# A change to a kernel

A Trainium2 kernel in raw Bass. Each change is traced through the code before it is run; then its result is given, and at the end why.

## The inputs

From the reference program:

~~~python
D_MODEL = 1024
BATCH = 1
SEQ = 512
DEPTH = 2
N_HEADS = D_MODEL // 128
HEAD_DIM = 64
ATTN_W = N_HEADS * 2 * HEAD_DIM
CONV_CH = D_MODEL
CONV_K = 31
D_FF = ((8 * D_MODEL // 3 + 255) // 256) * 256
NUM_BUCKETS = 32
MAX_DISTANCE = 128
Q_BLOCK = 128
N_BRANCH = 2
MIX_IN = 3 * ATTN_W + 2 * CONV_CH + N_BRANCH * D_MODEL
N_MOD = 9
EPS = 1e-6
kernel_name = "hybrid_diffattn_conformer_conv_macaron_adaln"
_drawn_inputs = setup_inputs
def setup_inputs(seed: int = 0) -> dict:
    key = jax.random.key(seed)
    ks = jax.random.split(key, 32)
    def nrm(k, shape, scale):
        return jax.random.normal(k, shape, jnp.float32) * scale
    def gain(k, shape):
        return 1.0 + 0.05 * jax.random.normal(k, shape, jnp.float32)
    L, D = DEPTH, D_MODEL
    return {
        "x": nrm(ks[0], (BATCH, SEQ, D), 1.0),
        "c": nrm(ks[1], (BATCH, D), 1.0),
        "ffn1_norm": gain(ks[2], (L, D)),
        "ffn1_w_in": nrm(ks[3], (L, D, 2 * D_FF), D ** -0.5),
        "ffn1_w_out": nrm(ks[4], (L, D_FF, D), D_FF ** -0.5),
        "mix_norm": gain(ks[5], (L, D)),
        "w_mix_in": nrm(ks[6], (L, D, MIX_IN), D ** -0.5),
        "lambda_q1": nrm(ks[7], (L, HEAD_DIM), 0.1),
        "lambda_k1": nrm(ks[8], (L, HEAD_DIM), 0.1),
        "lambda_q2": nrm(ks[9], (L, HEAD_DIM), 0.1),
        "lambda_k2": nrm(ks[10], (L, HEAD_DIM), 0.1),
        "subln_gain": gain(ks[11], (L, 2 * HEAD_DIM)),
        "w_attn_branch": nrm(ks[12], (L, ATTN_W, D), ATTN_W ** -0.5),
        "conv_dw": nrm(ks[13], (L, CONV_K, CONV_CH), CONV_K ** -0.5),
        "conv_dw_bias": nrm(ks[14], (L, CONV_CH), 0.02),
        "conv_ln_gain": gain(ks[15], (L, CONV_CH)),
        "conv_ln_bias": nrm(ks[16], (L, CONV_CH), 0.02),
        "w_conv_branch": nrm(ks[17], (L, CONV_CH, D), CONV_CH ** -0.5),
        "w_mix_out": nrm(ks[18], (L, D, D), D ** -0.5),
        "ffn2_norm": gain(ks[19], (L, D)),
        "ffn2_w_in": nrm(ks[20], (L, D, 2 * D_FF), D ** -0.5),
        "ffn2_w_out": nrm(ks[21], (L, D_FF, D), D_FF ** -0.5),
        "ada_w": nrm(ks[22], (L, D, N_MOD * D), 0.5 * D ** -0.5),
        "ada_b": nrm(ks[23], (L, N_MOD * D), 0.02),
        "rel_bias": nrm(ks[24], (N_HEADS, NUM_BUCKETS), 0.5),
        "final_norm": gain(ks[25], (D,)),
    }
def setup_inputs(seed=0):
    import zlib
    import numpy as np
    out = dict(_drawn_inputs(seed))
    spreads = {}
    factors = {'ffn1_norm': 5.051,
     'mix_norm': 4.316,
     'lambda_q1': 5.259,
     'lambda_k1': 59.56,
     'lambda_q2': 8.0,
     'lambda_k2': 8.0,
     'subln_gain': 6.356,
     'conv_dw_bias': 8.0,
     'conv_ln_gain': 6.245,
     'conv_ln_bias': 28.801,
     'ffn2_norm': 5.474}
    for name, (base, spread) in spreads.items():
        noise = np.random.default_rng([zlib.crc32(name.encode()), seed]).standard_normal(out[name].shape)
        drawn = base * np.exp(spread * noise) if base else spread * noise
        out[name] = __import__('jax').numpy.asarray(drawn.astype(out[name].dtype))
    for name, factor in factors.items():
        out[name] = (out[name] * factor).astype(out[name].dtype)
    return out
~~~

## The kernel

This version passes the check below. Parts that the changes do not touch are left out, as marked.

~~~python
import math
from contextlib import ExitStack
import numpy as np
import concourse.bass as bass
from concourse import mybir
from concourse.bass import ds
F32 = mybir.dt.float32
F32R = mybir.dt.float32r
ACT = mybir.ActivationFunctionType
AX = mybir.AxisListType
ALU = mybir.AluOpType
P = 128
D = 1024
TOK = 512
DEPTH = 2
HEADS = D // 128
HD = 64
CK = 31
PADL = CK - 1
FF = ((8 * D // 3 + 255) // 256) * 256
# ... lines 21 to 24 left out
KT = D // P
FT = FF // P
QB = TOK // P
# ... lines 28 to 81 left out
def build(nc, a, onehot, out):
    ctx = ExitStack()
    names = {}
    def sem(name):
        if name not in names:
            names[name] = ctx.enter_context(nc.semaphore(name))
        return names[name]
# ... lines 89 to 96 left out
    KB = 1024
    X = at("x_res", [P, KT, TOK], F32)
    h0 = place[0]
    HHI = at("h_hi", [P, KT, TOK], F32R)
# ... lines 101 to 103 left out
    raw = [at(f"w_raw{s}", [P, 8, P], F32) for s in range(2)]
    whi = [at(f"w_hi{s}", [P, 8, P], F32R) for s in range(2)]
    wlo = [at(f"w_lo{s}", [P, 8, P], F32R) for s in range(2)]
    SQ = at("squares", [P, TOK], F32)
# ... lines 108 to 110 left out
    T = [at(f"scaled{i}", [P, TOK], F32) for i in range(2)]
# ... lines 112 to 118 left out
    OT = at("o_t", [P, TOK], F32)
# ... lines 120 to 123 left out
    ident = at("ident", [P, P], F32)
# ... lines 125 to 134 left out
    SHP = at("shift_parts", [P, 3, KT, 2], F32R)
    wshift = at("w_shift", [P, 2], F32)
    CW = at("conv_taps", [P, DEPTH * HEADS, CK], F32)
# ... lines 138 to 154 left out
    AOHI = at("ao_hi", [P, KT, TOK], F32R, r0)
    AOLO = at("ao_lo", [P, KT, TOK], F32R, r0 + 16 * KB)
# ... lines 157 to 166 left out
    VT = at("v_t", [P, TOK], F32, ph + 4 * KB)
    V = at("v", [P, QB, P], F32, ph + 6 * KB)
    WT = at("weights_t", [P, QB, TOK], F32, ph + 8 * KB)
    GB = at("gate_b", [P, KT, TOK], F32, ph)
    CLO = at("conv_lo", [P, KT, TOK], F32R, ph + 16 * KB)
    PR = [[at(f"probs{par}_{m}", [P, (3 + par) * P], F32, ph + 16 * KB + par * 3 * KB + m * (3 + par) * 512)
# ... lines 173 to 178 left out
    ADA0 = at("ada_first", [P, KT, 2 * D], F32, r0)
    XS = at("x_rows", [P, QB, D], F32, r0 + 64 * KB)
    s0 = r0 + 80 * KB
    PV = [at(f"param_rows{l}", [P, P], F32, s0 + 512 * l) for l in range(DEPTH)]
# ... lines 183 to 188 left out
    ACC0 = at("ada_acc_first", [P, 2 * D], F32, raw_at)
    BR = at("bias_row", [P, TOK + P], F32, s0 + 12448)
    CWR = at("tap_rows", [P, DEPTH, D], F32, h0)
    YO = at("y_rows", [P, QB, D], F32, h0)
    yroot = at("y_root", [P, QB], F32)
    yrstd = at("y_rstd", [P, QB], F32)
    bank = [ctx.enter_context(nc.psum_tensor(f"bank{i}", [P, TOK], F32)) for i in range(8)]
    G = bank[0:2]
    S = bank[2:4]
    TP = bank[4:6]
    O = bank[6]
    AUX = bank[7]
# ... lines 201 to 206 left out
    AOHI2, AOLO2, CW2 = flat(AOHI), flat(AOLO), flat(CW)
    HHI2, HLO2 = flat(HHI), flat(HLO)
    BD = nc.dram_tensor("bias_rows", [HEADS + 1, P * (TOK + P)], F32, kind="Internal")
    w_in = [a["ffn1_w_in"].rearrange("l (k p) f -> p (l k) f", p=P), a["ffn2_w_in"].rearrange("l (k p) f -> p (l k) f", p=P)]
# ... lines 211 to 215 left out
    w_ada = a["ada_w"].rearrange("l (k p) f -> p (l k) f", p=P)
    def param_rows(l):
        r = 0
        for name, n in (("ffn1_norm", KT), ("mix_norm", KT), ("ffn2_norm", KT), ("conv_dw_bias", KT),
                        ("conv_ln_gain", KT), ("conv_ln_bias", KT), ("subln_gain", 1), ("ada_b", NMOD * KT)):
            yield r, n, a[name][l, :].rearrange("(r c) -> r c", c=P)
            r += n
        assert r == PC
    block = ctx.enter_context(nc.Block())
    w_raw = [sem(f"w_raw_in{s}") for s in range(2)]
    w_hi = [sem(f"w_hi_done{s}") for s in range(2)]
    w_lo = [sem(f"w_lo_done{s}") for s in range(2)]
    w_used = [sem(f"w_used{s}") for s in range(2)]
    acc_read = [sem(f"acc_read{b}") for b in range(2)]
    @block.sync
    def _(sp):
        def slab(pair, slot, src, n=8):
            sp.wait_ge(w_lo[slot], pair)
# ... lines 234 to 247 stand in the diff
                with sp.Fori(0, KT // 2) as i:
                    for m in range(6):
                        p = pair + PAIR0[f"ffn{w + 1}_out"] + i * 3 + m // 2
                        slab(p, m % 2, cols(w_out[w], l * FT + sum(OUTG[:m % 3]), OUTG[m % 3], i * (2 * P) + (m // 3) * P), OUTG[m % 3])
                if w == 1:
                    continue
                with sp.Fori(0, HEADS) as h:
                    for m in range(6):
                        slab(pair + PAIR0["mix"] + h * 3 + m // 2, m % 2, cols(w_mix, l * KT, 8, h * P + m * D))
                for name, wt, c0 in (("gb", w_mix, 6 * D), ("ab", w_ab, 0), ("brb", w_cb, 0), ("mo", w_mo, 0)):
# ... lines 258 to 267 stand in the diff
    def _(pool):
        pool.memset(ident[:, :], 0.0).then_inc(sem("ident0"), 1)
        pool.memset(invd[:, :], 1.0 / D).then_inc(sem("consts"), 1)
        pool.memset(eps[:, :], EPS).then_inc(sem("consts"), 1)
        pool.memset(minus_half[:, :], -0.5).then_inc(sem("minus_half"), 1)
# ... lines 273 to 282 stand in the diff
                    .then_inc(sem("lambda_in"), 16)
        pool.wait_ge(sem("minus_half"), 1)
        pool.wait_ge(sem("row_var"), 1)
        pool.tensor_tensor(row_rstd[:, :], row_var[:, :], minus_half[:, :].to_broadcast([P, QB]), ALU.pow)\
            .then_inc(sem("row_rstd"), 1)
        def ada_chunk(layer, m, seq):
            for k in range(KT):
# ... lines 290 to 293 left out
                pool.dma_start(ada_raw[k % 4][:, :], w_ada[:, ds(layer * KT + k, 1), ds(m * D, D)].rearrange("p o f -> p (o f)"))\
                    .then_inc(sem(f"ada_in{k % 4}"), 16)
        pool.wait_ge(sem("ada0_step"), 2 * KT)
        pool.wait_ge(sem("br_copied"), 2)
        for c in range(HEADS):
            src = BD[0, :]
            pool.dma_start(bass.AP(src.tensor, src.offset + c * (P // HEADS) * (TOK + P),
                                   [[P * (TOK + P), HEADS], [TOK + P, P // HEADS], [1, TOK + P]]), BR[:, :]).then_inc(sem("br_out"), 16)
# ... lines 302 to 304 left out
        for l in range(DEPTH):
            with pool.Fori(0, CHUNKS_IN[0]) as g:
                ada_chunk(l, g + 2, l * NMOD + g)
            with pool.Fori(0, CHUNKS_OUT) as g:
                ada_chunk(l, g + (2 + CHUNKS_IN[0]), l * NMOD + CHUNK_SEQ["ffn1_out"] + g)
            with pool.Fori(0, HEADS) as h:
# ... lines 311 to 313 left out
            if l + 1 < DEPTH:
                with pool.Fori(0, CHUNKS_IN[1]) as g:
# ... lines 316 to 320 left out
    def _(act):
        def w_hi_next(slot):
            act.wait_ge(w_raw[slot], 2 * 16)
            act.activation(whi_next[slot][:, :, :], raw[slot][:, :, :], ACT.Copy).then_inc(w_hi[slot], 1)
        def w_hi_part(pair, slot, n=8):
            act.wait_ge(w_raw[slot], (pair + 1) * 16)
            act.wait_ge(w_used[slot], pair)
            act.activation(whi[slot][:, 0:n, :], raw[slot][:, 0:n, :], ACT.Copy).then_inc(w_hi[slot], 1)
# ... lines 329 to 341 left out
        def norm_units(l, k, pair):
# ... lines 343 to 347 left out
            for j in range(KT):
# ... lines 349 to 352 left out
                if j in ENTRY_SPLITS and not first:
                    w_hi_part(pair + 1, ENTRY_SPLITS[j])
        def plain_hi(n, j):
            act.wait_ge(sem("ac_ready"), n + 1)
            act.activation(tile(HHI2, j), tile(X2, j), ACT.Copy, scale=AC[:, n % 3, ds(j, 1)]).then_inc(sem("plain_hi"), 1)
        def out_gain(j):
            if j >= 2:
                act.wait_ge(sem("yt_ready"), j - 1)
            act.activation(T[j % 2][:, :], X[:, j, :], ACT.Copy, scale=PT2[:, j:j + 1]).then_inc(sem("y_gained"), 1)
        def out_copy(j):
            act.wait_ge(sem("yt_ready"), j + 1)
            act.activation(YO[:, :, j * P:(j + 1) * P], TP[j % 2][:, :].rearrange("p (t c) -> p t c", c=P), ACT.Copy)\
# ... lines 365 to 369 left out
        act.dma_start(PV2[KT:2 * KT, :], a["c"][0, :].rearrange("(r c) -> r c", c=P)).then_inc(sem("rows2_in"), 16)
        act.dma_start(PV2[0:KT, :], a["final_norm"].rearrange("(r c) -> r c", c=P)).then_inc(sem("rows2_in"), 16)
        act.dma_start(TBR[0:HEADS, :], a["rel_bias"]).then_inc(sem("table_in"), 16)
        act.dma_start(OH[0:BUCKETS + 1, :], onehot).then_inc(sem("table_in"), 16)
        for l in range(DEPTH):
            for r0_, r1_ in ((0, 16), (16, CK)):
# ... lines 376 to 415 stand in the diff
            act.dma_start(BT[:, :], src).then_inc(sem("bt_in"), 16)
        for l in range(DEPTH):
            for w in range(2):
                n_in, n_out = f"ffn{w + 1}_in", f"ffn{w + 1}_out"
                norm_units(l, 2 * w, l * PAIRS + PAIR0[n_in])
                act.wait_ge(sem("first_gate"), l * 2 + w + 1)
                act.activation(T[0][:, :], F[1][:, :], ACT.Tanh, scale=0.5).then_inc(sem("g_tanh"), 1)
                w_hi_part(l * PAIRS + PAIR0[n_in] + 2, 0)
                act.wait_ge(sem("first_s"), l * 2 + w + 1)
                act.activation(SHI[:, 0, :], F[0][:, :], ACT.Copy).then_inc(sem("s_hi"), 1)
                def ffn_tile(i, split=True, gate=G[0]):
                    p = l * PAIRS + PAIR0[n_in] + i
                    u = l * USES + USE0[n_in] + i
                    if split:
                        w_hi_part(p + 1, 0)
                    act.wait_ge(acc_read[0], u)
                    act.activation(T[0][:, :], gate[:, :], ACT.Tanh, scale=0.5).then_inc(sem("g_tanh"), 1)
                    w_hi_part(p + 1, 1)
                    act.wait_ge(acc_read[1], u + 1)
                    act.activation(tile(SHI2, i), F[0][:, :], ACT.Copy).then_inc(sem("s_hi"), 1)
                ffn_tile(1, False, TP[0])
                with act.Fori(2, FT) as i:
# ... lines 438 to 446 left out
                def out_pair(i):
                    for m in range(6):
# ... lines 449 to 452 left out
                        if not (last and i == KT // 2 - 1 and m >= 4):
                            w_hi_part(l * PAIRS + PAIR0[n_out] + i * 3 + m // 2 + 1, m % 2,
                                      OUTG[(m + 2) % 3] if m < 4 else 8)
                        if m % 3 == 2 and not last:
                            plain_hi(l * 3 + 1 + 2 * w, i * 2 + m // 3)
# ... lines 458 to 474 left out
                def weights(i, hh):
                    act.wait_ge(sem("t_ready"), hh * 4 + (QB - i))
                    act.activation(WT[:, 0:i + 1, i * P:(i + 1) * P],
                                   TP[i % 2][:, 0:(i + 1) * P].rearrange("p (j t) -> p j t", t=P),
                                   ACT.Copy).then_inc(sem("wt_ready"), 1)
# ... lines 480 to 491 left out
                def head_hi(hh, hi):
                    act.wait_ge(sem("o_turned"), hh + 1)
                    act.activation(hi, AUX[:, :], ACT.Copy, scale=subg[:, ds(l, 1)]).then_inc(sem("ao_hi"), 1)
                def mix(h, first):
# ... lines 496 to 509 left out
                    if first:
                        act.wait_ge(sem("first_qk"), 2 * l + 2)
                        act.activation(QHI[:, :], F[1][:, :], ACT.Copy).then_inc(sem("qk_hi"), 1)
                        act.activation(KHI[:, :], SQ[:, :], ACT.Copy).then_inc(sem("qk_hi"), 1)
                    else:
                        weights(1, hh - 1)
                        w_hi_part(p + 1, 0)
                        act.activation(QHI[:, :], G[0][:, :], ACT.Copy, scale=-HD ** -0.5).then_inc(sem("qk_hi"), 1)
# ... lines 518 to 520 left out
                        act.activation(KHI[:, :], G[1][:, :], ACT.Copy).then_inc(sem("qk_hi"), 1)
                        head_scale(hh - 1)
                    w_hi_part(p + 2, 0)
                    act.activation(VT[:, :], G[0][:, :], ACT.Copy).then_inc(acc_read[0], 1)
# ... lines 525 to 529 left out
                    act.activation(T[1][:, :], G[1][:, :], ACT.Copy, scale=0.5).then_inc(acc_read[1], 1)
                    act.wait_ge(sem("vtp_ready"), hh + 1)
                    act.activation(V[:, :, :].rearrange("p j e -> p (j e)"), TP[0][:, :], ACT.Copy).then_inc(sem("v_ready"), 1)
# ... lines 533 to 538 left out
                    act.activation(F[1][:, :], G[0][:, :], ACT.Tanh, scale=0.5).then_inc(acc_read[0], 1)
# ... lines 540 to 545 left out
                    act.activation(tile(GA2, h), G[1][:, :], ACT.Tanh, scale=0.5).then_inc(acc_read[1], 1)
# ... lines 547 to 558 left out
                for j in range(KT):
# ... lines 560 to 563 left out
                    if j < KT // 2:
                        act.activation(GB[:, 2 * j, :], G[0][:, :], ACT.Tanh, scale=0.5).then_inc(acc_read[0], 1)
# ... lines 566 to 574 left out
                    if j < KT // 2:
                        act.activation(GB[:, 2 * j + 1, :], G[1][:, :], ACT.Tanh, scale=0.5).then_inc(acc_read[1], 1)
                    if j == 0:
                        head_scale(l * HEADS + HEADS - 1)
                    if j == LN_MEAN:
                        act.wait_ge(sem("aux_ready"), l * AUXN + AUX_MEAN + 1)
                        act.activation(F[1][:, :], AUX[:, :], ACT.Copy).then_inc(sem("aux_read"), 1)
                    conv_norm(j, 1)
                with act.Fori(0, KT // 2) as i:
                    for t in range(2):
                        w_hi_part(l * PAIRS + PAIR0["brb"] + i + 1, t)
                        act.wait_ge(sem("merged"), l * KT + i * 2 + (t + 1))
                        act.activation(tile(MHI2, i * 2 + t), F[t][:, :], ACT.Copy).then_inc(sem("m_hi"), 1)
# ... lines 588 to 595 left out
        for t in (2, 3):
            act.activation(YO[:, t, 0:D - P], YO[:, t, 0:D - P], ACT.Copy, scale=yrstd[:, t:t + 1]).then_inc(sem("y_scaled_act"), 1)
        act.wait_ge(sem("bt_in"), 16 * (DEPTH * HEADS + 1))
    @block.vector
    def _(dve):
# ... lines 601 to 616 left out
        def unit_scale(u, b, first, src):
            dve.wait_ge(sem("unit_hi"), u if first else u - 1)
            dve.tensor_tensor(T[b][:, :], src, RSTD[:, :], ALU.mult).then_inc(sem("unit_t"), 1)
        def unit_gain(u, b, first, src, gain):
            dve.wait_ge(sem("unit_lo"), u if first else u - 1)
            dve.scalar_tensor_tensor(out=T[b][:, :], in0=src, scalar=gain, in1=RSTD[:, :],
                                     op0=ALU.mult, op1=ALU.mult).then_inc(sem("unit_t"), 1)
# ... lines 624 to 643 left out
        def norm_units(l, k, pair, rows):
# ... lines 645 to 650 left out
            def read_bank(t):
                dve.wait_ge(w_used[t], pair + 1)
                dve.tensor_tensor((F[1], SQ)[t][:, :], G[t][:, :], RSTD[:, :], ALU.mult).then_inc(acc_read[t], 1)
# ... lines 654 to 691 left out
        def plain_lo(n, j):
            dve.wait_ge(sem("plain_hi"), n * KT + j + 1)
            dve.scalar_tensor_tensor(out=tile(HLO2, j), in0=tile(X2, j), scalar=AC[:, n % 3, ds(j, 1)],
                                     in1=tile(HHI2, j).bitcast(F32), op0=ALU.mult, op1=ALU.subtract).then_inc(sem("plain_lo"), 1)
        def update_x(pair, slot, bank_use, t, k, j):
            dve.wait_ge(w_used[slot], pair + 1)
            dve.scalar_tensor_tensor(out=tile(X2, j), in0=G[t][:, :], scalar=GC[:, k, ds(j, 1)], in1=tile(X2, j),
                                     op0=ALU.mult, op1=ALU.add).then_inc(acc_read[t], 1)
# ... lines 700 to 721 left out
        def first_parts(part, n):
            dve.wait_ge(sem("ada0_step"), (n + 1) * KT)
            dve.transpose(ACC[:, :], ACC0[:, part * D:(part + 1) * D]).then_inc(sem("first_turned"), 1)
            dve.wait_ge(sem("first_turned"), n + 1)
            dve.wait_ge(sem("scale0_summed"), n)
            dve.tensor_reduce(RED[:, :], ACC[:, :].rearrange("p (b r) -> p b r", r=32), AX.X, ALU.add)\
                .then_inc(sem("first_parts"), 1)
        def quarter_columns(c0):
            for q in range(4):
                quarter = slice(q * 32, (q + 1) * 32)
                ins = dve.tensor_tensor(MODC[quarter, c0:c0 + KT], O[quarter, q:D // 32:4],
                                        PT[quarter, PC_ADA + c0:PC_ADA + c0 + KT], ALU.add)
            return ins
        def chunk_columns(layer, hc, turn):
            dve.wait_ge(sem("mod_summed"), turn + 1)
            for q in range(4):
                quarter = slice(q * 32, (q + 1) * 32)
                ins = dve.tensor_tensor(MODC[quarter, ds(layer * (NMOD * KT) + hc * 4, KT)], O[quarter, q:D // 32:4],
                                        PT[quarter, ds(layer * PC + PC_ADA + hc * 4, KT)], ALU.add)
            ins.then_inc(sem("modc_ready"), 1)
        def scale_columns(l, k):
            return dve.scalar_tensor_tensor(out=AC[:, k, :], in0=MODC[:, ds(l * (NMOD * KT) + (3 * k + 1) * KT, KT)],
                                            scalar=1.0, in1=PT[:, ds(l * PC + PC_NORM[k], KT)], op0=ALU.add, op1=ALU.mult)
        def gate_columns(l, k):
            return dve.tensor_scalar(GC[:, k, :], MODC[:, ds(l * (NMOD * KT) + (3 * k + 2) * KT, KT)],
                                     0.5 if k == 1 else 0.25, None, ALU.mult)
# ... lines 748 to 751 left out
        dve.tensor_copy(PT2[:, :], O[:, 0:2 * KT]).then_inc(sem("pt_ready"), 1)
        dve.wait_ge(sem("consts"), 3)
        for q in range(4):
            quarter = slice(q * 32, (q + 1) * 32)
            ins = dve.tensor_copy(SELG[quarter, :].rearrange("r (q c) -> r q c", c=32),
                                  ident[quarter, q * 32:(q + 1) * 32].unsqueeze(1).to_broadcast([32, 4, 32]))
        ins.then_inc(sem("selg"), 1)
        def bias_table():
            dve.wait_ge(sem("tbp_ready"), 1)
            dve.tensor_scalar(TB[0:BUCKETS, :], TP[0][0:BUCKETS, 0:HEADS], -1.0, None, ALU.mult).then_inc(sem("tb_rows"), 1)
# ... lines 762 to 765 left out
        def first_step(part, name, k):
            acc, cut = ACC0[:, part * D:(part + 1) * D], slice(part * D, (part + 1) * D)
            dve.wait_ge(sem(f"ada0_{name}{k}"), 16)
            if k == 0:
                dve.tensor_scalar(acc, ADA0[:, 0, cut], CA[:, 0:1], None, ALU.mult).then_inc(sem("ada0_step"), 1)
                return
            dve.wait_ge(sem("ada0_step"), (1 - part) * KT + k)
            dve.scalar_tensor_tensor(out=acc, in0=ADA0[:, k, cut], scalar=CA[:, k:k + 1], in1=acc,
                                     op0=ALU.mult, op1=ALU.add).then_inc(sem("ada0_step"), 1)
# ... lines 775 to 781 stand in the diff
            dve.wait_ge(sem("ptp_ready"), l + 2)
            dve.tensor_copy(PT[:, l * PC:(l + 1) * PC], TP[l][:, 0:PC]).then_inc(sem("pt_ready"), 1)
        dve.wait_ge(sem("pt_ready"), 1 + DEPTH)
        dve.wait_ge(sem("scale0_summed"), 1)
        quarter_columns(KT).then_inc(sem("scale0_ready"), 1)
        dve.wait_ge(sem("scale0_ready"), 1)
        scale_columns(0, 0).then_inc(sem("ac_ready"), 1)
        dve.wait_ge(sem("ac_ready"), 1)
# ... lines 790 to 803 left out
        for l in range(DEPTH):
            for w in range(2):
                n_in, n_out = f"ffn{w + 1}_in", f"ffn{w + 1}_out"
                norm_units(l, 2 * w, l * PAIRS + PAIR0[n_in], (1.0, 1.0))
                if l == 0 and w == 0:
                    dve.wait_ge(sem("lambda_in"), 16 * 4 * DEPTH)
                    for m in range(DEPTH):
                        for n in range(2):
                            dve.tensor_tensor_reduce(LV[:, m, 2 * n, :], LV[:, m, 2 * n, :], LV[:, m, 2 * n + 1, :], 1.0, 0.0,
                                                     ALU.mult, ALU.add, lam_dot[:, 2 * m + n:2 * m + n + 1]).then_inc(sem("lam_dots"), 1)
# ... lines 814 to 817 left out
                dve.wait_ge(sem("g_tanh"), f * FT + 1)
                dve.scalar_tensor_tensor(out=T[1][:, :], in0=T[0][:, :], scalar=1.0, in1=F[1][:, :],
                                         op0=ALU.add, op1=ALU.mult).then_inc(sem("first_t"), 1)
                w_lo_part(l * PAIRS + PAIR0[n_in] + 2, 0)
                dve.wait_ge(sem("first_t"), f + 1)
                dve.scalar_tensor_tensor(out=F[0][:, :], in0=SQ[:, :], scalar=wshift[:, 1:2], in1=T[1][:, :],
                                         op0=ALU.add, op1=ALU.mult).then_inc(sem("first_s"), 1)
                dve.wait_ge(sem("s_hi"), f * FT + 1)
                dve.tensor_tensor(SLO[:, 0, :], F[0][:, :], SHI[:, 0, :].bitcast(F32), ALU.subtract).then_inc(sem("s_lo"), 1)
                def ffn_tile(i, seq=0, steps=(), split=True, banks=G):
# ... lines 828 to 831 left out
                    dve.wait_ge(sem("g_tanh"), (l * 2 + w) * FT + i + 1)
                    dve.wait_ge(acc_read[1], u)
                    dve.scalar_tensor_tensor(out=T[1][:, :], in0=T[0][:, :], scalar=1.0, in1=banks[0][:, :],
                                             op0=ALU.add, op1=ALU.mult).then_inc(acc_read[0], 1)
# ... lines 836 to 840 left out
                    dve.wait_ge(sem("s_lo"), (l * 2 + w) * FT + i)
                    dve.tensor_tensor(F[0][:, :], banks[1][:, :], T[1][:, :], ALU.mult).then_inc(acc_read[1], 1)
                    dve.wait_ge(sem("s_hi"), (l * 2 + w) * FT + i + 1)
# ... lines 844 to 862 left out
                if l == 0 and w == 0:
                    dve.wait_ge(sem("lam_exps"), 1)
                    for n in range(DEPTH):
# ... lines 866 to 869 left out
                        dve.tensor_scalar(subg[:, n:n + 1], PT[:, n * PC + PC_SUB:n * PC + PC_SUB + 1], 1.0 - lam_init, None,
                                          ALU.mult).then_inc(sem("lam_ready"), 1)
# ... lines 872 to 874 left out
                    scale_columns(l + 1, 0).then_inc(sem("ac_ready"), 1)
                    shift_columns(l + 1, 0)
                    dve.wait_ge(sem("ac_ready"), l * 3 + 4)
# ... lines 878 to 880 left out
                    gate_columns(l, 0).then_inc(sem("ac_ready"), 1)
                    shift_columns(l, 1)
                    dve.wait_ge(sem("ac_ready"), l * 3 + 2)
# ... lines 884 to 922 left out
                g.then_inc(sem("ac_ready"), 1)
# ... lines 924 to 927 left out
                def taps(h, lo, hi):
                    q = l * HEADS + h
                    for t in range(lo, hi):
                        wt = CW2[:, ds(q * CK + t, 1)]
                        if t == 0:
                            dve.wait_ge(sem("cw_ready"), DEPTH)
# ... lines 934 to 952 left out
                def head_lo(hh, lo, hi):
                    dve.wait_ge(sem("ao_hi"), hh + 1)
                    dve.scalar_tensor_tensor(out=lo, in0=AUX[:, :], scalar=subg[:, ds(l, 1)], in1=hi.bitcast(F32),
                                             op0=ALU.mult, op1=ALU.subtract).then_inc(sem("ao_lo"), 1)
                def mix(h, first):
# ... lines 958 to 979 left out
                    def combine(i):
# ... lines 981 to 985 left out
                        dve.scalar_tensor_tensor(out=p0, in0=p1, scalar=rlam[:, par:par + 1], in1=p0,
                                                 op0=ALU.mult, op1=ALU.add).then_inc(sem("w_ready"), 1)
                    def query_lo():
                        dve.wait_ge(sem("qk_hi"), 2 * hh + 1)
                        dve.scalar_tensor_tensor(out=QLO[:, :], in0=G[0][:, :], scalar=-HD ** -0.5, in1=QHI[:, :].bitcast(F32),
                                                 op0=ALU.mult, op1=ALU.subtract).then_inc(acc_read[0], 1)
                    def key_lo():
                        dve.wait_ge(sem("qk_hi"), 2 * hh + 2)
                        dve.tensor_tensor(KLO[:, :], G[1][:, :], KHI[:, :].bitcast(F32), ALU.subtract).then_inc(acc_read[1], 1)
                    if first:
                        n = l * 3 + 1
                        dve.wait_ge(sem("shift_read"), 2 * n + 2)
                        dve.tensor_scalar(F[1][:, :], F[1][:, :], -HD ** -0.5, wshift[:, 0:1], ALU.mult, ALU.add).then_inc(sem("first_qk"), 1)
# ... lines 999 to 1042 left out
                    dve.scalar_tensor_tensor(out=Z[:, PADL:PADL + TOK], in0=F[1][:, :], scalar=1.0, in1=T[1][:, :],
                                             op0=ALU.add, op1=ALU.mult).then_inc(sem("z_ready"), 1)
# ... lines 1045 to 1055 left out
                for j in range(KT):
                    p = l * PAIRS + PAIR0["gb"] + j
                    for t in range(2):
                        if j >= KT // 2:
                            n = 2 * (j - KT // 2) + t
                            dve.wait_ge(w_used[t], p + 1)
                            dve.scalar_tensor_tensor(out=GA[:, n, :], in0=GA[:, n, :], scalar=1.0, in1=G[t][:, :],
                                                     op0=ALU.add, op1=ALU.mult).then_inc(acc_read[t], 1)
# ... lines 1064 to 1100 left out
                with dve.Fori(0, KT // 2) as i:
                    for t in range(2):
# ... lines 1103 to 1106 left out
                        dve.scalar_tensor_tensor(out=T[t][:, :], in0=tile(GB2, j), scalar=1.0, in1=G[t][:, :],
                                                 op0=ALU.add, op1=ALU.mult).then_inc(acc_read[t], 1)
# ... lines 1109 to 1116 left out
                with dve.Fori(0, KT // 2) as i:
# ... lines 1118 to 1121 left out
                        add_square((l * 3 + 1) * KT, i * 2 + t)
                        w_lo_part(p + 1, t)
                        plain_lo(l * 3 + 2, i * 2 + t)
        j = KT - 1
        dve.wait_ge(sem("y_root"), 1)
        dve.reciprocal(yrstd[:, :], yroot[:, :]).then_inc(sem("y_rstd"), 1)
# ... lines 1128 to 1139 stand in the diff
            pe.wait_ge(w_hi[slot], pair + 1)
            pe.wait_ge(w_lo[slot], pair + 1)
            for k in range(n):
                if ready:
                    ready(k0 + k)
                if k in at:
# ... lines 1146 to 1149 left out
                mm = pe.matmul(acc, wl, hi[:, k0 + k, :], start=False, stop=last and k == n - 1)
            mm.then_inc(w_used[slot], 1)
        def two_slabs(pair, use, ready, shift=None, at={}, banks=G, late=False, weights=(whi, wlo)):
            lag = 4
            for k in range(KT + lag):
                if k in at:
                    at[k]()
                for slot, n in ((1, k - lag), (0, k)):
                    if not 0 <= n < KT:
                        continue
                    if n == 0:
                        pe.wait_ge(w_hi[slot], pair + 1)
                        pe.wait_ge(w_lo[slot], pair + 1)
                        if banks is G:
# ... lines 1164 to 1170 left out
                        pe.matmul(S[slot][:, 0:2], wh, SHP[:, shift, n, :], start=n == 0, stop=False)
                        pe.matmul(S[slot][:, 0:2], wl, SHP[:, shift, n, :], start=False, stop=n == KT - 1)
                    mm = pe.matmul(acc, wl, HHI[:, n, :], start=False, stop=n == KT - 1)
                    if n == KT - 1:
                        if not late:
                            mm.then_inc(w_used[slot], 1)
# ... lines 1177 to 1182 stand in the diff
                for slot in range(2):
                    for n in range(KT):
                        wh, wl = whi[slot][:, n, :], wlo[slot][:, n, :]
                        pe.matmul(S[slot][:, 0:2], wh, SHP[:, shift, n, :], start=n == 0, stop=False)
                        mm = pe.matmul(S[slot][:, 0:2], wl, SHP[:, shift, n, :], start=False, stop=n == KT - 1)
                    mm.then_inc(w_used[slot], 1)
        def entry(l, k, name):
# ... lines 1190 to 1193 left out
            two_slabs(pair, use, lambda j: pe.wait_ge(sem("plain_lo"), n * KT + j + 1), k,
                      {3: lambda: norm_mean(l * AUXN + AUX_NORM[k], n * KT)} if n else {}, late=n == 0)
            two_slabs(pair + 1, use + 1, lambda j: pe.wait_ge(sem("unit_lo"), l * UNITS + UNIT_NORM[k] + j + 1),
                      banks=G if name == "mix" else TP, weights=(whi, wlo) if n else (whi_next, wlo_next))
        def turn_rows(j):
# ... lines 1199 to 1201 left out
            for t in range(QB):
                mm = pe.transpose(TP[j % 2][:, t * P:(t + 1) * P], T[j % 2][:, t * P:(t + 1) * P], ident[:, :])
            mm.then_inc(sem("yt_ready"), 1)
# ... lines 1205 to 1209 left out
        def mean(aux, src):
            pe.wait_ge(sem("aux_read"), aux)
            pe.matmul(AUX[:, :], invd[:, :], src, start=True, stop=True).then_inc(sem("aux_ready"), 1)
        def norm_mean(aux, n8):
            pe.wait_ge(sem("row_sums"), QB)
            pe.wait_ge(sem("ssum_add"), n8)
            mean(aux, SSUM[:, :])
        def first_sum(n):
            pe.wait_ge(sem("first_parts"), n + 1)
            return pe.matmul(O[:, 0:D // 32], SELG[:, :], RED[:, :], start=True, stop=True)
        def mod_sum_parts(turn):
            pe.wait_ge(sem("acc_parts"), turn)
            pe.wait_ge(sem("modc_ready"), turn)
            pe.matmul(O[:, 0:D // 32], SELG[:, :], RED[:, :], start=True, stop=True).then_inc(sem("mod_summed"), 1)
# ... lines 1224 to 1238 stand in the diff
        wide = TBX[0:BUCKETS + 1, :, :].rearrange("b h c -> b (h c)")
        pe.matmul(TP[1][:, :], wide, OH[0:BUCKETS + 1, 0:TOK], start=True, stop=True)
        pe.matmul(TP[0][:, 0:P], wide, OH[0:BUCKETS + 1, TOK:TOK + P], start=True, stop=True).then_inc(sem("br_ready"), 1)
        pe.wait_ge(sem("rows_in"), 16 * 8 * DEPTH)
        pe.wait_ge(sem("br_copied"), 2)
        for l in range(DEPTH):
            pe.transpose(TP[l][:, 0:PC], PV[l][0:PC, :], ident[0:PC, 0:PC]).then_inc(sem("ptp_ready"), 1)
        pe.wait_ge(sem("taps_in"), 16 * 2 * DEPTH)
        for l in range(DEPTH):
# ... lines 1248 to 1257 stand in the diff
            pe.wait_ge(sem("o_scaled"), l * HEADS * QB)
            for w in range(2):
                n_in, n_out = f"ffn{w + 1}_in", f"ffn{w + 1}_out"
                def ffn_tile(i, reads=0):
                    p = l * PAIRS + PAIR0[n_in] + i
                    u = l * USES + USE0[n_in] + i - reads
                    pe.wait_ge(acc_read[0], u)
                    slab(p, 0, G[0][:, :], HHI, HLO)
                    pe.wait_ge(acc_read[1], u)
                    slab(p, 1, G[1][:, :], HHI, HLO)
# ... lines 1268 to 1270 left out
                if chunks:
                    with pe.Fori(0, chunks) as g:
# ... lines 1273 to 1277 left out
                with pe.Fori(PEELED + chunks * GROUP, FT) as i:
                    ffn_tile(i)
                last = l * 3 + 1 + 2 * w == DEPTH * 3
                def out_pair(i):
# ... lines 1282 to 1291 left out
                    for m in range(6):
# ... lines 1293 to 1296 left out
                        pe.wait_ge(sem("s_lo"), (l * 2 + w) * FT + (k0 + OUTG[g]))
                        slab(l * PAIRS + PAIR0[n_out] + i * 3 + m // 2, m % 2, G[t][:, :], SHI, SLO,
# ... lines 1299 to 1308 left out
                def turn_weights(i, hh):
# ... lines 1310 to 1315 left out
                    for j in range(i + 1):
                        mm = pe.transpose(TP[i % 2][:, j * P:(j + 1) * P], PR[i % 2][0][:, j * P:(j + 1) * P], ident[:, :])
                    mm.then_inc(sem("t_ready"), 1)
                def values(hh):
                    pe.wait_ge(sem("wt_ready"), hh * 4 + 4)
                    pe.wait_ge(sem("o_scaled"), hh * QB)
                    for t in range(QB):
                        for j in range(t + 1):
                            mm = pe.matmul(O[:, t * P:(t + 1) * P], WT[:, j, t * P:(t + 1) * P], V[:, j, :],
                                           start=(j == 0), stop=(j == t))
                    mm.then_inc(sem("o_ready"), 1)
                def turn_output(hh):
                    pe.wait_ge(sem("o_scaled"), (hh + 1) * QB)
                    pe.wait_ge(sem("ao_lo"), hh)
                    for t in range(QB):
                        mm = pe.transpose(AUX[:, t * P:(t + 1) * P], OT[:, t * P:(t + 1) * P], ident[:, :])
                    mm.then_inc(sem("o_turned"), 1)
                def mix(h, first):
# ... lines 1334 to 1336 left out
                    def scores(i):
                        si, n = hh * 4 + (QB - 1 - i), (i + 1) * P
                        pe.wait_ge(sem("max_done"), si * 2)
                        for term, (q, k) in enumerate(((QHI, KHI), (QHI, KLO), (QLO, KHI))):
                            for m in range(2):
                                mm = pe.matmul(S[m][:, 0:n], q[m * HD:(m + 1) * HD, i * P:(i + 1) * P],
                                               k[m * HD:(m + 1) * HD, 0:n], start=term == 0, stop=term == 2)
                        mm.then_inc(sem("s_ready"), 1)
                    def turn_v():
                        pe.wait_ge(acc_read[0], b + 2)
                        pe.wait_ge(sem("wt_ready"), hh * 4)
                        for j in range(QB):
                            mm = pe.transpose(TP[0][:, j * P:(j + 1) * P], VT[:, j * P:(j + 1) * P], ident[:, :])
                        mm.then_inc(sem("vtp_ready"), 1)
# ... lines 1351 to 1413 left out
        for t in range(QB):
            mm = pe.matmul(AUX[:, t:t + 1], SQ[:, t * P:(t + 1) * P], invd[:, 0:1], start=False, stop=t == QB - 1)
        mm.then_inc(sem("y_means"), 1)
# ... lines 1417 to 1438 left out
~~~

## The check

Each version is built for the chip and then run in the instruction-level simulator with its race detector on. The run must end, and the outputs must be finite and agree with the reference within bounds. A version can fail by a data race, a semaphore race, a deadlock, NaN or inf, wrong values, a read of memory that it has not written, or a refusal by the build. The simulator fills memory that was never written with NaN and refuses most reads of bytes that still belong to an earlier tile.

## Change 1, to the kernel above

~~~diff
--- before.py
+++ after.py
@@ -234,14 +234,18 @@
             sp.dma_start(raw[slot][:, 0:n, :], src).then_inc(w_raw[slot], 16)
         def cols(w, k0, n, c0):
             return w[:, ds(k0, n), ds(c0, P)]
+        for k in range(KT):
+            sp.dma_start(ADA0[:, k, D:2 * D], w_ada[:, k, D:2 * D]).then_inc(sem(f"ada0_scale{k}"), 16)
         for t in range(QB):
             sp.dma_start(XS[:, t, :], a["x"][0, t * P:(t + 1) * P, :]).then_inc(sem(f"x_in{t}"), 16)
-        for r, n, src in param_rows(0):
-            sp.dma_start(PV[0][r:r + n, :], src).then_inc(sem("rows_in"), 16)
+        for s in range(2):
+            sp.dma_start(raw[s][:, :, :], cols(w_in[0], 0, KT, s * FF)).then_inc(w_raw[s], 16)
+        for k in range(KT):
+            sp.dma_start(ADA0[:, k, 0:D], w_ada[:, k, 0:D]).then_inc(sem(f"ada0_shift{k}"), 16)
         for l in range(DEPTH):
             pair = l * PAIRS
             for w in range(2):
-                with sp.Fori(0, FT) as i:
+                with sp.Fori(1 if l + w == 0 else 0, FT) as i:
                     p = pair + PAIR0[f"ffn{w + 1}_in"] + i
                     slab(p, 0, cols(w_in[w], l * KT, 8, i * P))
                     slab(p, 1, cols(w_in[w], l * KT, 8, i * P + FF))
@@ -258,10 +262,9 @@
                     with sp.Fori(0, KT // 2) as i:
                         for t in range(2):
                             slab(pair + PAIR0[name] + i, t, cols(wt, l * KT, 8, i * (2 * P) + t * P + c0))
-        for n in range(QB):
-            t = n // 2 + 2 * (n % 2)
-            sp.wait_ge(sem("y_last"), QB)
-            sp.wait_ge(sem(("y_scaled_dve", "y_scaled_act")[n % 2]), n // 2 + 1)
+        for n, t in enumerate((2, 0, 3, 1)):
+            sp.wait_ge(sem("y_last"), n + 1)
+            sp.wait_ge(sem(("y_scaled_act", "y_scaled_dve")[n % 2]), n // 2 + 1)
             sp.dma_start(out[0, t * P:(t + 1) * P, :], YO[:, t, :]).then_inc(sem("y_out"), 16)
         sp.wait_ge(sem("y_out"), 16 * QB)
     @block.gpsimd
@@ -273,10 +276,7 @@
         pool.wait_ge(sem("ident0"), 1)
         pool.affine_select(out=ident[:, :], in_=ident[:, :], compare_op=ALU.not_equal, fill=1.0, base=0,
                            pattern=[[-1, P]], channel_multiplier=1).then_inc(sem("consts"), 1)
-        for k in range(KT):
-            pool.dma_start(ADA0[:, k, D:2 * D], w_ada[:, k, D:2 * D]).then_inc(sem(f"ada0_scale{k}"), 16)
-        for k in range(KT):
-            pool.dma_start(ADA0[:, k, 0:D], w_ada[:, k, 0:D]).then_inc(sem(f"ada0_shift{k}"), 16)
+        pool.wait_ge(w_raw[1], 16)
         for l in range(DEPTH):
             for n, name in enumerate(("lambda_q1", "lambda_k1", "lambda_q2", "lambda_k2")):
                 pool.dma_start(LV[:, l, n, :], bass.AP(a[name].tensor, l * HD, [[0, P], [1, HD]]))\
@@ -376,40 +376,42 @@
                 act.dma_start(CWR[r0_:r1_, l, :], a["conv_dw"][l, r0_:r1_, :]).then_inc(sem("taps_in"), 16)
         act.wait_ge(sem("pt_ready"), 1)
         act.activation(CA[:, :], PT2[:, KT:2 * KT], ACT.Silu).then_inc(sem("ca_ready"), 1)
-        for r, n, src in param_rows(1):
-            act.dma_start(PV[1][r:r + n, :], src).then_inc(sem("rows_in"), 16)
+        for l in range(DEPTH):
+            for r, n, src in param_rows(l):
+                act.dma_start(PV[l][r:r + n, :], src).then_inc(sem("rows_in"), 16)
+        act.wait_ge(sem("br_ready"), 1)
+        act.activation(BR[:, 0:TOK], TP[1][:, :], ACT.Copy).then_inc(sem("br_copied"), 1)
+        act.activation(BR[:, TOK:TOK + P], TP[0][:, 0:P], ACT.Copy).then_inc(sem("br_copied"), 1)
+        act.wait_ge(sem("tapsp_ready"), DEPTH)
+        for l in range(DEPTH):
+            act.activation(CW2[:, l * HEADS * CK:(l + 1) * HEADS * CK], G[l][:, 0:HEADS * CK], ACT.Copy)\
+                .then_inc(sem("cw_ready"), 1)
         act.wait_ge(sem("consts"), 3)
         for n in range(2 * QB):
             t, half = n // 2, n % 2
             act.wait_ge(sem("xp_ready"), n + 1)
             act.activation(X[:, half * 4:half * 4 + 4, t * P:(t + 1) * P],
                            bank[2 + half][:, :].rearrange("p (j t) -> p j t", t=P), ACT.Copy).then_inc(sem("x_ready"), 1)
-        act.wait_ge(sem("br_ready"), 1)
-        act.activation(BR[:, 0:TOK], TP[1][:, :], ACT.Copy).then_inc(sem("br_copied"), 1)
-        act.activation(BR[:, TOK:TOK + P], TP[0][:, 0:P], ACT.Copy).then_inc(sem("br_copied"), 1)
+        act.wait_ge(sem("cw_ready"), DEPTH)
+        for j in range(KT):
+            act.wait_ge(sem("x_ready"), 2 * QB - 1 + j // 4)
+            plain_hi(0, j)
+            if j < 2:
+                w_hi_part(0, j)
         for t in range(QB):
             if t >= 2:
                 act.wait_ge(sem("rows_squared"), t - 1)
             act.activation(JUNK[t % 2][:, :], XS[:, t, :], ACT.Square, accum_out=row_sq[:, t:t + 1]).then_inc(sem("rows_squared"), 1)
         act.wait_ge(sem("rows_squared"), QB)
         act.activation(row_var[:, :], row_sq[:, :], ACT.Identity, bias=eps[:, 0:1], scale=1.0 / D).then_inc(sem("row_var"), 1)
-        act.wait_ge(sem("tapsp_ready"), DEPTH)
-        for l in range(DEPTH):
-            act.activation(CW2[:, l * HEADS * CK:(l + 1) * HEADS * CK], G[l][:, 0:HEADS * CK], ACT.Copy)\
-                .then_inc(sem("cw_ready"), 1)
         for s in range(2):
-            w_hi_part(0, s)
+            w_hi_next(s)
         act.wait_ge(sem("ssum_clear"), 1)
         act.wait_ge(sem("row_rstd"), 1)
         for t in range(QB):
             act.activation(SSUM[:, t * P:(t + 1) * P], ident[:, :], ACT.Copy, scale=row_rstd[:, t:t + 1]).then_inc(sem("row_sums"), 1)
-        act.wait_ge(sem("cw_ready"), DEPTH)
-        for j in range(KT):
-            plain_hi(0, j)
         act.wait_ge(sem("aux_ready"), 1)
         act.activation(RSTD[:, :], AUX[:, :], ACT.Copy, scale=float(D)).then_inc(sem("aux_read"), 1)
-        for s in range(2):
-            w_hi_next(s)
         def load_bias_tile(h):
             src = BD[ds(h, 1), :]
             src = bass.AP(src.tensor, src.offset + (P - 1), [[TOK + P - 1, P], [1, TOK]])
@@ -775,7 +777,7 @@
         dve.wait_ge(sem("ca_ready"), 1)
         for k in range(KT):
             first_step(1, "scale", k)
-            if k == 3:
+            if k == 1:
                 bias_table()
         first_parts(1, 0)
         for l in range(DEPTH):
@@ -1128,12 +1130,12 @@
         dve.wait_ge(sem("y_rstd"), 1)
         dve.wait_ge(sem("yt_ready"), KT)
         dve.wait_ge(sem("y_copied"), KT - 1)
-        for t in (2, 3, 0, 1):
+        for t in (2, 0, 3, 1):
             dve.tensor_scalar(YO[:, t, j * P:D], TP[j % 2][:, t * P:(t + 1) * P], yrstd[:, t:t + 1], None, ALU.mult)\
                 .then_inc(sem("y_last"), 1)
-        for t in (0, 1):
-            dve.tensor_scalar(YO[:, t, 0:D - P], YO[:, t, 0:D - P], yrstd[:, t:t + 1], None, ALU.mult)\
-                .then_inc(sem("y_scaled_dve"), 1)
+            if t < 2:
+                dve.tensor_scalar(YO[:, t, 0:D - P], YO[:, t, 0:D - P], yrstd[:, t:t + 1], None, ALU.mult)\
+                    .then_inc(sem("y_scaled_dve"), 1)
     @block.tensor
     def _(pe):
         def slab(pair, slot, acc, hi, lo, k0=0, n=8, first=True, last=True, ready=None, at=()):
@@ -1177,6 +1179,7 @@
                     elif shift is not None and slot == 1:
                         mm.then_inc(sem("plain_read"), 1)
             if late:
+                norm_mean(0, 0)
                 pe.wait_ge(sem("scale0_ready"), 1)
                 first_sum(1).then_inc(sem("mod_summed"), 1)
                 pe.wait_ge(sem("shift_parts"), 2)
@@ -1224,15 +1227,6 @@
         pe.wait_ge(sem("consts"), 3)
         pe.wait_ge(sem("rows2_in"), 32)
         pe.transpose(O[:, 0:2 * KT], PV2[0:2 * KT, :], ident[0:2 * KT, 0:2 * KT]).then_inc(sem("ptp_ready"), 1)
-        for n in range(2 * QB):
-            t, half = n // 2, n % 2
-            if n >= 2:
-                pe.wait_ge(sem("x_ready"), n - 1)
-            pe.wait_ge(sem(f"x_in{t}"), 16)
-            for j in range(4):
-                mm = pe.transpose(bank[2 + half][:, j * P:(j + 1) * P], XS[:, t, (half * 4 + j) * P:(half * 4 + j + 1) * P],
-                                  ident[:, :])
-            mm.then_inc(sem("xp_ready"), 1)
         pe.wait_ge(sem("table_in"), 32)
         pe.transpose(TP[0][0:BUCKETS, 0:HEADS], TBR[0:HEADS, :], ident[0:HEADS, 0:HEADS]).then_inc(sem("tbp_ready"), 1)
         pe.wait_ge(sem("tbx_ready"), 1)
@@ -1248,10 +1242,19 @@
             for h in range(HEADS):
                 mm = pe.transpose(G[l][:, h * CK:(h + 1) * CK], CWR[0:CK, l, h * P:(h + 1) * P], ident[0:CK, 0:CK])
             mm.then_inc(sem("tapsp_ready"), 1)
-        pe.wait_ge(sem("pt_ready"), 1)
-        pe.wait_ge(sem("selg"), 1)
-        first_sum(0).then_inc(sem("scale0_summed"), 1)
-        norm_mean(0, 0)
+        for n in range(2 * QB):
+            t, half = n // 2, n % 2
+            if n == 2 * QB - 2:
+                pe.wait_ge(sem("pt_ready"), 1)
+                pe.wait_ge(sem("selg"), 1)
+                first_sum(0).then_inc(sem("scale0_summed"), 1)
+            if n >= 2:
+                pe.wait_ge(sem("x_ready"), n - 1)
+            pe.wait_ge(sem(f"x_in{t}"), 16)
+            for j in range(4):
+                mm = pe.transpose(bank[2 + half][:, j * P:(j + 1) * P], XS[:, t, (half * 4 + j) * P:(half * 4 + j + 1) * P],
+                                  ident[:, :])
+            mm.then_inc(sem("xp_ready"), 1)
         pe.wait_ge(sem("pt_ready"), 1 + DEPTH)
         pe.wait_ge(sem("cw_ready"), DEPTH)
         for l in range(DEPTH):
~~~

### Trace

1. The hunks in order.
 - SP: the `ADA0` scale loads come first, then `XS`, then pair 0 of `raw`, then the `ADA0` shift loads. The `PV[0]` loads leave. The first `Fori` starts at 1.
 - SP tail: rows go out as t = 2, 0, 3, 1, with new wait values.
 - Pool: the `ADA0` loads leave and `w_raw[1]` >= 16 is waited for.
 - ACT: both `PV` loads; the `BR` and `CW2` copies precede the `X` copies; `plain_hi(0, j)` and `w_hi_part(0, j)` precede the squares; `w_hi_next` precedes `SSUM` and `RSTD`.
 - DVE: `bias_table` moves to k == 1.
 - DVE tail: `y_last` and `y_scaled_dve` interleave.
 - PE: `norm_mean(0, 0)` moves into the `late` block, and the `X` transposes move after the taps with `first_sum(0)` inside them.

2. SP weights. Does any slab get loaded twice or missed? Pair 0 goes directly: s = 0 reads column 0, s = 1 reads column `FF`, the same as `slab(0, ..)` at i = 0. Its old wait was `w_lo` >= 0, which was empty. The loop then starts at p = 1 with `w_lo[slot]` >= 1, continues to p = 21, and other (l, w) start at 0. Each slot gets 16 per pair, so `w_hi_part(0, j)` needs 16 and `w_hi_next` needs 32. Pair 1's DMA is issued only after `w_lo` = 1, hence after pair 0 landed. The two DMAs on one semaphore therefore do not overlap, which is the hazard the Trainium skill's DMA page warns of for shared semaphores.

3. Pool's wait. `w_raw[1]` reaches 16 only through pair 0 of slot 1, and later increments only raise it. SP issues that DMA with no wait before it, so Pool cannot be held by its own later work. `lambda_in` follows, then `row_var` and `row_rstd`. The shift loads on their own semaphores `ada0_shift{k}` stay at 16 each.

4. `rows_in`. `param_rows` yields 8 items, and two layers give 16 DMAs, 256 counts; PE waits 16 * 8 * 2 = 256. All now come from ACT, and PE waits for the full total, so no partial count is trusted.

5. The PE, ACT and DVE start, checked for a cycle. PE transposes `PV2` to `O`; DVE copies `PT2` (`pt_ready` 1); ACT does Silu (`ca_ready`), issues the `PV` loads and waits `br_ready`. DVE runs scale steps 0 and 1, which need only SP loads and `ca_ready`, then `bias_table`, which waits `tbp_ready`. PE gives that directly after `table_in`, no longer behind the `X` transposes. PE then gives `br_ready`, ACT copies `BR` (`br_copied` 2), PE turns `PV` into `TP[l]` and the taps into `G[l]`, and ACT copies `CW2`. No link points backwards in the printed lines; part of `bias_table` is left out.

6. The moved `X` loop. At n = 0, 1 banks 2 and 3 are free. At n = 2 PE waits `x_ready` >= 1, at n = 7 it waits 6, the copy that freed the same bank. At n = 6 it first waits `pt_ready` >= 1, `selg`, and `first_parts` >= 1 inside `first_sum(0)`. `first_parts` comes after eight scale steps on DVE, and none of them needs `x_ready`. So transposes 6 and 7 are delayed, not blocked. `O` was read by the `PT2` copy before `pt_ready` 1, so the new write to `O` is ordered.

7. `plain_hi` before the rest. It reads `X[:, j, :]`. For j = 0 to 3 the wait is `x_ready` >= 7: half 0 is written at n = 0, 2, 4, 6, and the seventh increment is n = 6. For j = 4 to 7 it is 8, which covers n = 7. ACT is strict FIFO by the Trainium skill's tensor-engine page, yet the explicit wait is what orders the data here. `HHI` shares `h0` with `CWR`; `cw_ready` >= 2 precedes, and the copies follow `tapsp_ready`, after PE read `CWR`. `plain_hi` also waits `ac_ready` >= 1, which DVE gives after `scale0_summed` and the `PT` copies. PE supplies both without `plain_hi`.

8. Squares moved later. `XS` is still read by ACT after `plain_hi`. Who could overwrite it? `SHI` and `SLO` belong to the FFN, whose first writes follow later ACT instructions on the same queue and `s_hi`. The placement of `JUNK` is left out, so an overlap there cannot be tested. `eps` is covered by `consts` >= 3.

9. `w_hi_next` before `SSUM`. Can this hang? It waits `w_raw` 32, so SP needs `w_lo[slot]` 1, which DVE gives from `w_hi` 1 of `w_hi_part(0, j)`. Those are issued at j = 0 and 1, before. A cycle would need DVE to wait for `aux_read` or `row_sums` before splitting pair 0. Lines 790 to 803 are left out; nothing printed makes such a wait. The address of `whi_next` is left out too; before it, ACT has passed `xp_ready` 8 and `rows_squared` 4, so reads by PE of the start-up rows are finished.

10. `norm_mean(0, 0)` in the `late` block. The call resolves when `entry` runs, after the definition. `late` is `n == 0` only, so there is one call; other entries call it through `at[3]`. It waits `row_sums` 4, `ssum_add` 0, `aux_read` 0. ACT reaches `row_sums` from `w_hi_next`, `ssum_clear` and `row_rstd`, none needing this PE point. PE's first slab pair needs `plain_lo`, whose printed wait is `plain_hi`, without `RSTD`. `aux_ready` 1 then frees ACT's `RSTD`, and the second `two_slabs` needs `unit_lo` later. `first_sum(1)` keeps `scale0_ready`, so `O` was read first. `AUX` has no printed earlier user.

11. Other banks. `G` is reused by the first slabs after `cw_ready` 2, which PE still waits for. `TP` is reused after `pt_ready` 3. `S` is used for shift sums after `plain_lo`, itself after `x_ready` 8 through `plain_hi`.

12. Tail. DVE order: last column of t = 2, 0, scaling of 0, then 3, 1, scaling of 1. SP n = 0 takes t = 2: `y_last` 1, `y_scaled_act` 1. n = 1 takes t = 0: 2 and `y_scaled_dve` 1. n = 2 takes t = 3: 3 and act 2. n = 3 takes t = 1: 4 and dve 2. Column ranges are disjoint, and `y_copied` >= KT - 1 precedes the in-place scaling. Every row is fully written before it leaves.

13. Forecast. No printed line gives a failure. The riskiest new access is `plain_hi` reading `X` and writing `HHI` early, closed by `x_ready` >= 2 * QB - 1 + j // 4 and by `cw_ready`. What remains is the unseen placement of `JUNK` and `whi_next` and DVE lines 790 to 803. A pass is expected.

Verdict before the run: it passes the check (chance of passing: 80 in 100).

### Result

The version passed the check. It also gave the right result on a Trainium2 chip.

## Why change 1 passed

A near version failed with a data race:

~~~text
RaceCondition: Single-core race (core 0)
READ(x_res_49) without proper synchronization with prior op WRITE(x_res_49) which is Activation instruction #36, but this READ is only synchronized with Activation instructions through #35.
Prior Instruction I-1222 : ACT Activation wait:S[xp_ready]>=7 out=[dt.float32@x_res_49_set+384:[[4096, 128], [512, 4], [1, 128]]] in=[dt.float32@bank2_set:[[512, 128], [1, 512]], 0, 1, 0] func=ActivationFunctionType.Copy  update:S[x_ready]++1
[cut]
~~~

From that version to this one:

~~~diff
--- before.py
+++ after.py
@@ -395,4 +395,5 @@
         act.wait_ge(sem("cw_ready"), DEPTH)
         for j in range(KT):
+            act.wait_ge(sem("x_ready"), 2 * QB - 1 + j // 4)
             plain_hi(0, j)
             if j < 2:
~~~

The easiest place to break is ACT reading `X` in `plain_hi(0, j)` straight after the copies that fill it. Both sides run on one engine, so it takes a wait on a semaphore count or an explicit drain to order them.

In the kernel before the change, the `CW2` copies came after the `X` copies. The wait `cw_ready` >= `DEPTH` before `plain_hi` therefore covered those copies too, and so did ACT's `rows_squared` >= `QB`, since the squares also stood between the `X` copies and `plain_hi`. The change puts the `CW2` copies before the `X` copies and the squares after `plain_hi`, so neither wait covers them now.

PE's `pe.wait_ge(sem("x_ready"), n - 1)` reaches 6 at n = 7, and ACT learns of it through `xp_ready` >= 8. That covers only the copies up to n = 5.

The near version's message fits. Activation #36 waits `xp_ready` >= 7 and writes `x_res` from +384, four blocks of 128: the copy n = 6 (t = 3, half 0). The read is covered only through #35. The message does not name the reader; it is likely `plain_hi(0, 0)`.

The one added line, `act.wait_ge(sem("x_ready"), 2 * QB - 1 + j // 4)`, asks 7 for j = 0 to 3 and 8 for j = 4 to 7. A race of the upper half with n = 7 is not run. The rule comes from the message: same-engine issue order does not order the read after the write. The Trainium skill's VectorE page supports it with stale same-engine reads measured.

The trace in hindsight. The forecast was right. Step 7 decided it: it recounted the waits 7 and 8 against the copies n = 6 and n = 7, and said that the explicit wait, not the queue, orders the data. It did not say that the moved `CW2` copies and the moved squares had taken away the old cover. 

Step 8 (`JUNK`, and where `SHI` and `SLO` lie), step 9 (`whi_next` and the omitted DVE lines), step 5 (part of `bias_table`) and step 10 (the giver of `ssum_clear`) rested on left-out lines. The result settles those doubts for this build: no hang and no reported overlap.

To carry over. When start-up copies are reordered on one engine, check whether a semaphore wait that stood after them still counts a later instruction of that engine; if the counted instruction moved ahead, a same-engine read needs another wait that covers the copies, such as one on the copies' own count, or an explicit drain.
